# A change to a kernel

A Trainium2 kernel in raw Bass. Each change is traced through the code before it is run; then its result is given, and at the end why.

## The inputs

From the reference program:

~~~python
D_MODEL = 2048
BATCH = 1
SEQ = 256
DEPTH = 2
N_MIXERS = 3
EPS = 1e-6
Q_BLOCK = 128
MLSTM_HEADS = 8
MLSTM_DV = D_MODEL // MLSTM_HEADS
MLSTM_DQK = MLSTM_DV // 2
MLSTM_CHUNK = 128
MLSTM_CONV = 3
MLSTM_QK_CH = 2 * MLSTM_HEADS * MLSTM_DQK
MLSTM_COLS = MLSTM_QK_CH + 2 * MLSTM_HEADS * MLSTM_DV + 4 * MLSTM_HEADS
MLA_HEADS = D_MODEL // 128
MLA_NOPE = 128
MLA_ROPE = 64
MLA_DV = 128
MLA_KV_RANK = 512
ROPE_BASE = 10000.0
MLA_COLS = MLA_HEADS * (MLA_NOPE + MLA_ROPE) + MLA_KV_RANK + MLA_ROPE
DIL_GROUPS = ((128, 1), (512, 4), (2048, 16))
DIL_HEADS = D_MODEL // 256
DIL_DH = 128
DIL_COLS = len(DIL_GROUPS) * 3 * DIL_HEADS * DIL_DH
N_EXPERTS = 16
N_GROUPS = 4
EXPERTS_PER_GROUP = N_EXPERTS // N_GROUPS
TOP_K = 2
D_EXPERT = D_MODEL // 4
kernel_name = "hybrid_mlstm_mla_dilated_moe_encoder"
~~~

The reference program's inputs, by name, type and shape:

~~~text
x: float32 [1, 256, 2048]
norm_mix: float32 [2, 2048]
norm_ffn: float32 [2, 2048]
a_w_in: float32 [1, 2048, 6176]
a_conv_w: float32 [1, 3, 2048]
a_gate_b: float32 [1, 32]
a_out_norm: float32 [1, 2048]
a_w_out: float32 [1, 2048, 2048]
b_w_in: float32 [1, 2048, 3648]
b_kv_norm: float32 [1, 512]
b_w_ukv: float32 [1, 512, 4096]
b_q_norm: float32 [1, 192]
b_k_norm: float32 [1, 192]
b_w_out: float32 [1, 2048, 2048]
c_w_in: float32 [0, 2048, 9216]
c_q_norm: float32 [0, 3, 128]
c_k_norm: float32 [0, 3, 128]
c_w_out: float32 [0, 1024, 2048]
router_w: float32 [2048, 16]
router_b: float32 [16]
moe_w_gate: float32 [2, 16, 2048, 512]
moe_w_up: float32 [2, 16, 2048, 512]
moe_w_down: float32 [2, 16, 512, 2048]
~~~

## The kernel

This version passes the check below. Parts that the changes do not touch are left out, as marked.

~~~python
import concourse.bass as bass
from concourse import mybir
from contextlib import ExitStack
P = 128
D = 2048
SEQ = 256
NT = SEQ // P
DC = D // P
EPS = 1e-6
UNIT_K = 4
UNIT_C = 512
RING = 8
# ... lines 13 to 18 left out
HEADS_B = 16
NOPE = 128
ROPE = 64
HALF = ROPE // 2
DQ_B = NOPE + ROPE
DV_B = 128
RANK = 512
RC = RANK // P
Q_COLS = HEADS_B * DQ_B
N_EXP = 16
# ... lines 29 to 32 left out
PAIRS = N_EXP // 2
SLOTS = 64
EXTRA = SEQ // SLOTS - 1
OVER_PAIRS = EXTRA * (N_EXP // 2)
PAIR_UNITS = 24
LAYER_PAIRS = PAIRS + OVER_PAIRS
# ... lines 39 to 48 left out
V_MIX = 0
# ... lines 50 to 66 left out
PAIR_Q = 2 * DQ_B
# ... lines 68 to 84 left out
PLACE, TURN = places()
S_CKV = U_MOE0
S_PAIRS = S_CKV + 4
S_BOUT = S_PAIRS + 5 * (HEADS_B // 2)
S_ALL = S_BOUT + 16
# ... lines 90 to 95 stand in the diff
OUT_BANKS = (((6, 7), (0, 1), (2, 3), (0, 1)), ((6, 7), (4, 5), (1, 3), (0, 2)))
# ... lines 97 to 102 left out
    def __init__(self, eng, sem, base=0):
        self.eng, self.sem, self.base, self.n = eng, sem, base, 0
# ... lines 105 to 108 left out
def trunk(nc, w, out):
# ... lines 110 to 116 left out
    with ctx:
        def sb(name, shape, dt=f32):
            return ctx.enter_context(nc.sbuf_tensor(name, shape, dt))
        sems = {}
        def sem(name):
            if name not in sems:
                sems[name] = ctx.enter_context(nc.semaphore(name))
            return sems[name]
# ... lines 125 to 127 left out
        def at(name, offset, shape, dt=f32):
            return nc.alloc_sbuf_tensor_at(name, shape, dt, offset=offset)
        def sb(name, shape, dt=f32):
            n = 4
            for d in shape[1:]:
                n *= d
            offset, top[0] = top[0], top[0] + (n + 31) // 32 * 32
            assert top[0] <= nc.sbuf_usable_end, (name, top[0])
            return at(name, offset, shape, dt)
        X = sb("X", [P, NT, D])
        XN = sb("XN", [P, NT, D])
        XTH = sb("XTH", [P, DC, SEQ], f32r)
        over_at = top[0]
        XTL = sb("XTL", [P, DC, SEQ], f32r)
# ... lines 142 to 144 left out
        ring, LO = [], []
# ... lines 146 to 155 left out
        SSQ = sb("SSQ", [P, 8])
        FLAG = sb("FLAG", [P, 2], i32)
        SM = sb("SM", [P, 2, 8])
        SMA = sb("SMA", [P, 2, NT * HEADS_A])
        MPB = sb("MPB", [P, NT])
# ... lines 161 to 166 stand in the diff
        TRI = CON[:, C_TRI:C_TRI + P]
        ONES = CON[:, C_ONE:C_ONE + P]
        AREA_W = 13760
# ... lines 170 to 176 stand in the diff
            at_, views = 0, {}
            for name, shape in sizes:
                n = 1
                for s in shape:
                    n *= s
                v = whole[:, at_:at_ + n]
                if len(shape) == 2:
                    v = v.rearrange("p (a b) -> p a b", a=shape[0])
                if len(shape) == 3:
                    v = v.rearrange("p (a b c) -> p a b c", a=shape[0], b=shape[1])
                views[name] = v
                at_ += n
            assert at_ <= limit, at_
            return views
# ... lines 191 to 204 left out
        b_ = carve(AREA, 11704, [
# ... lines 206 to 212 stand in the diff
        def gate_types(v, y):
# ... lines 214 to 220 stand in the diff
            ("KEY", (NT, N_EXP)), ("G1", (NT * 4 * N_EXP,)), ("G2", (NT * 4 * N_EXP,)),
# ... lines 222 to 228 stand in the diff
        def pair_slots(v):
# ... lines 230 to 251 left out
        def vec(at, n=1):
            return VEC[:, ds(at, n)]
        def vec4(at):
            return VEC[:, at:at + 4].unsqueeze(2).broadcast_to([P, 4, P])
        def ps4(bank):
            return PS[:, bank, :].rearrange("p (a b) -> p a b", a=4)
# ... lines 258 to 272 left out
        def _(sp):
# ... lines 274 to 302 left out
            def experts(layer, base):
                wg, wu = gate_rows(layer)
                wd = down_rows(layer)
                def sources(i):
                    for q in range(4):
                        for m in (wg, wu):
                            for e in range(2):
                                yield m[2 * i + e, q]
                    for c in range(FC):
                        for e in range(2):
                            yield wd[2 * i + e, c]
                first = list(sources(0))
                if layer == 0:
                    sp.wait_ge(sem("xt_ready"), 8)
                else:
                    sp.wait_ge(sem("ot_ready"), 4)
                for k in range(2):
                    sp.dma_start(flat(EARLY_AT[k]), first[EARLY[k]]).then_inc(sem("early_loaded_0"), 16)
                for n, src in enumerate(first):
                    if n in EARLY[2:4]:
                        sp.wait_ge(used, base)
                        sp.dma_start(flat(EARLY_AT[n - EARLY[0]]), src).then_inc(sem("early_loaded_1"), 16)
                    elif n not in EARLY:
                        unit(base + n - (len(EARLY) if n > EARLY[-1] else 0), src)
                with sp.Fori(0, PAIRS - 1) as i:
                    for n, src in enumerate(sources(i + 1)):
                        unit(base - len(EARLY) + PAIR_UNITS + n, src, i, PAIR_UNITS)
# ... lines 330 to 342 left out
            for t in range(NT):
                sp.dma_start(X[:, t, :], w["x"][0, t * P:(t + 1) * P, :]).then_inc(sem(f"x_loaded_{t}"), 16)
# ... lines 345 to 349 left out
            for n, (b, k) in enumerate(HEAD_ORDER):
# ... lines 351 to 358 stand in the diff
                    unit(U_PAIRS + 5 * i + n, b_in[n][:, :, i * PAIR_Q:(i + 1) * PAIR_Q])
                unit(U_PAIRS + 5 * i + 4, ukv[:, :, i * UNIT_C:(i + 1) * UNIT_C])
            b_out = k_view(w["b_w_out"][0])
# ... lines 362 to 379 stand in the diff
                pool.memset(part[:, :, :].bitcast(f32), 0.0).then_inc(sem("wg_zeroed"), 1)
            pool.memset(GBC[:, :], 0.0).then_inc(sem("wg_zeroed"), 1)
            for g in range(4):
                pool.wait_ge(sem("x0_hi"), g + 1)
                o = (slice(None), slice(4 * g, 4 * g + 4), slice(0, P))
                pool.tensor_tensor(XTL[o], XNT[:, g, :, :], XTH[o], ALU.subtract).then_inc(sem("x0_low"), 1)
            for n in range(8):
                g, t = divmod(n, NT)
                pool.wait_ge(sem("xt_hi"), n + 1)
                pool.tensor_tensor(pair_slots(HTL[:, t, g, 0:4 * P]), pair_slots(a_["T"][:, t, :]),
# ... lines 390 to 396 stand in the diff
                                           XTH[:, 4 * g:4 * g + 4, :], ALU.subtract).then_inc(sem("ot_ready"), 1)
                pool.wait_ge(sem("routed"), l + 1)
                flag = pool.value_load(FLAG[0:1, l:l + 1], min_val=0, max_val=1)
# ... lines 400 to 410 left out
                                pool.dma_start(flat(OV[n % 4]), src).then_inc(sem(f"over_loaded_{l}_{n % 4}"), 16)
# ... lines 412 to 421 stand in the diff
                pe.matmul(out, l[0], r[1], start=False, stop=False)
                return pe.matmul(out, l[1], r[0], start=False, stop=last)
            def token_unit(s, banks, lhs, k0, first, last, i=0):
                pe.wait_ge(sem("lo_ready"), s + 1 + 8 * i)
                n = width(s)
                for kk in range(UNIT_K):
                    for t in range(NT):
                        part = (HI[s % 2][:, kk, 0:n], LO[PLACE[stream(s)]][:, kk, 0:n])
                        mm = three(PS[:, banks[t], 0:n], lhs(k0 + kk, t), part,
                                   first and kk == 0, last and kk == UNIT_K - 1)
                mm.then_inc(used, 1)
# ... lines 433 to 439 left out
            def router_side(l, free, before):
# ... lines 441 to 447 left out
                def logits(b):
                    for t in range(NT):
                        pe.wait_ge(sem("x_columns"), 8 * l + 2 * b + t + 1)
                        for c in range(4 * b, 4 * b + 4):
                            last = pe.matmul(PS[:, 6 + t, 0:N_EXP], XTF[l][:, c, t * P:(t + 1) * P], RW[:, c, :],
                                             start=(c == 0), stop=(c == DC - 1))
                    return last
# ... lines 455 to 467 stand in the diff
            pe.transpose(PS[:, 7, 128:144], ROWS2[:, :], IDENT[0:16, 0:16]).then_inc(sem("vectors_turned"), 1)
# ... lines 469 to 528 left out
            for h in range(HEADS_A):
# ... lines 530 to 539 left out
                    pe.wait_ge(sem("xt_tmp"), h - 1)
# ... lines 541 to 567 left out
                pe.wait_ge(sem("dt_ready"), h + 1)
# ... lines 569 to 575 stand in the diff
                        pe.wait_ge(sem("intra_ready"), 4 * h + j - 1)
# ... lines 577 to 587 left out
            pe.wait_ge(sem("intra_ready"), 4 * HEADS_A)
# ... lines 589 to 595 stand in the diff
            pe.wait_ge(sem("xt_tmp"), 8)
# ... lines 597 to 612 left out
            def route(l):
# ... lines 614 to 618 left out
# ... lines 619 to 624 stand in the diff
                    for g in range(4):
                        bank = 2 + g % 2
                        if g >= 2:
                            pe.wait_ge(sem(m + "xg_ready"), 4 * j + g - 1)
                        for k in range(4):
                            c = 4 * g + k
                            for t in range(NT):
# ... lines 632 to 641 stand in the diff
                            .then_inc(sem(m + "scattered"), 1)
                def pair(m, j, arrived, slot, consumed, following, prev, own, uncounted=()):
# ... lines 644 to 660 left out
                            pe.wait_ge(sem(m + "x_added"), 8 * j)
# ... lines 662 to 701 left out
                pair(m, LAYER_PAIRS * l, first_arrived,
                     lambda n: EARLY_AT[n - EARLY[0]] if n in EARLY else ring[PLACE[place(n)]], used, True, False, False, EARLY)
# ... lines 704 to 716 stand in the diff
                            gather(m, j + PAIRS + LAYER_PAIRS * l)
                            pair(m, j + PAIRS + LAYER_PAIRS * l,
# ... lines 719 to 741 stand in the diff
                    pe.wait_ge(sem("q_read"), 2 * i)
# ... lines 743 to 796 left out
            for i in range(N_PAIR):
# ... lines 798 to 801 left out
# ... lines 802 to 807 stand in the diff
                            last = pe.transpose(PS[:, 2 + t, c * P:(c + 1) * P], b_["CKV"][:, t, c * P:(c + 1) * P], IDENT)
# ... lines 809 to 813 left out
                if i:
# ... lines 815 to 821 stand in the diff
# ... lines 822 to 849 left out
        def _(act):
            load = act.dma_start
            load(CON[:, C_ID:C_ID + P], w["consts"][:, C_ID:C_ID + P]).then_inc(sem("consts_loaded"), 16)
            load(ROWS[V_MIX:V_MIX + 32, :], w["norm_mix"].rearrange("l (c p) -> (l c) p", p=P)).then_inc(sem("vectors_loaded"), 16)
            load(ROWS[V_FFN:V_FFN + 32, :], w["norm_ffn"].rearrange("l (c p) -> (l c) p", p=P)).then_inc(sem("vectors_loaded"), 16)
            load(ROWS[V_CONV:V_CONV + 48, :], w["a_conv_w"].rearrange("a k (c p) -> (a k c) p", p=P)).then_inc(sem("vectors_loaded"), 16)
            load(ROWS[V_KV:V_KV + 4, :], w["b_kv_norm"].rearrange("a (c p) -> (a c) p", p=P)).then_inc(sem("vectors_loaded"), 16)
            load(ROWS2, w["a_out_norm"].rearrange("a (c p) -> (a c) p", p=P)).then_inc(sem("vectors_loaded"), 16)
            def high(s):
                u, n = stream(s), width(s)
                unit_arrived(act, u)
# ... lines 861 to 881 stand in the diff
                act.activation(XTH[:, 4 * g:4 * g + 4, t * P:(t + 1) * P], XNT[:, n, :, :], ACT.Copy).then_inc(sem("x0_hi"), 1)
# ... lines 883 to 888 left out
            for t in range(NT):
                act.wait_ge(sem(f"x_loaded_{t}"), 16)
                if t:
                    act.wait_ge(sem("squares"), 1)
                act.activation(SQUARE, X[:, t, :], ACT.Square, accum_out=SSQ[:, t:t + 1]).then_inc(sem("squares"), 1)
            act.wait_ge(sem("means"), 1)
            act.activation(SSQ[:, 4:6], SSQ[:, 2:4], ACT.Sqrt).then_inc(sem("roots"), 1)
# ... lines 896 to 951 left out
                    act.wait_ge(sem("xt_tmp"), 2 * g + t + 1)
                    act.activation(head_slots(HTH, g, slice(t * P, (t + 1) * P)), pair_slots(a_["T"][:, t, :]), ACT.Copy)\
                        .then_inc(sem("xt_hi"), 1)
            for h in range(HEADS_A):
# ... lines 956 to 971 left out
                if h % 2:
                    act.wait_ge(sem("unit_used"), u + 2)
                    if h >= 3:
                        act.wait_ge(sem("xt_ready"), h - 1)
                    for t in range(NT):
                        act.activation(a_["OGS"][:, t, :], PS[:, 6 + t, :], ACT.Sigmoid,
                                       scale=SSQ[:, 6 + t:7 + t]).then_inc(sem("o_free"), 1)
# ... lines 979 to 990 left out
            def squares(l, free, before, b):
                for t in range(NT):
                    act.wait_ge(sem(free), before + 2 * b + t + 1)
# ... lines 994 to 1001 stand in the diff
                if n in (9, 10, 14):
# ... lines 1003 to 1011 stand in the diff
                for t in range(NT):
                    act.activation(XN[:, t, :].rearrange("p (q k j) -> p q k j", q=4, k=UNIT_K),
                                   X[:, t, :].rearrange("p (q j k) -> p q k j", q=4, k=UNIT_K), ACT.Copy,
                                   scale=SSQ[:, 6 + t:7 + t]).then_inc(sem("xn_ffn"), 1)
                def pair(m, j, products):
                    products(16)
                    act.activation(m_["SIG"], PS[:, 0, :], ACT.Sigmoid).then_inc(sem(m + "sig"), 1)
                    act.wait_ge(sem(m + "a_turned"), j + 1)
                    act.activation(m_["AT"], ps4(7), ACT.Copy).then_inc(sem(m + "at_ready"), 1)
                    for d in range(4):
                        if d < 3:
                            act.wait_ge(sem(m + "y_done"), 3 * j + d + 1)
                        else:
                            products(24)
                        if d == 0:
                            act.wait_ge(sem(m + "sct_ready"), j + 1)
                        act.activation(YH[:, d, :], PS[:, 4 + d, :], ACT.Copy, scale=m_["GS"])\
                            .then_inc(sem(m + "y_ready"), 1)
                with act.Fori(0, PAIRS) as i:
                    pair("m_", i + LAYER_PAIRS * l, lambda n: act.wait_ge(sem("unit_used"), base - len(EARLY) + PAIR_UNITS * i + n))
                flag = act.value_load(FLAG[0:1, l:l + 1], min_val=0, max_val=1)
                with act.If(flag > 0):
                    with act.Fori(0, EXTRA) as q:
                        with act.Fori(0, PAIRS) as i:
                            j = q * PAIRS + i
                            pair("m_", j + PAIRS + LAYER_PAIRS * l,
                                 lambda n: act.wait_ge(sem(f"over_free_{l}"), 4 + PAIR_UNITS * j + n))
                with act.Else():
                    act.drain()
                    for name, per in OVER_ACT:
# ... lines 1042 to 1067 stand in the diff
                act.activation(CKH[:, :, t * P:(t + 1) * P], b_["T"][:, t, :].rearrange("p (a b) -> p a b", a=4), ACT.Copy)\
                    .then_inc(sem("ckt_hi"), 1)
            def q_copy(i):
                act.wait_ge(sem("unit_used"), U_PAIRS + 5 * i + 4)
# ... lines 1072 to 1078 stand in the diff
                    act.activation(b_["KVP"][:, 2 * (i % 2) + t, :], PS[:, 4 + t, :], ACT.Copy).then_inc(sem("kv_read"), 1)
            def roots(i):
                act.wait_ge(sem("qk_means"), i + 1)
                act.activation(b_["RT"], b_["SS"], ACT.Sqrt).then_inc(sem("qk_roots"), 1)
            def heads_copy(i):
                for p in range(2):
                    act.wait_ge(sem("nope_turned"), 2 * i + p + 1)
                    act.activation(QKN[p], PS[:, 2 * p, :], ACT.Copy).then_inc(sem("nope_ready"), 1)
                act.wait_ge(sem("rope_turned"), i + 1)
                act.activation(QKR, PS[:, 1, :], ACT.Copy).then_inc(sem("rope_ready"), 1)
# ... lines 1089 to 1148 left out
            for b in range(4):
                if b < 3:
                    high(S_BOUT + 13 + b)
                squares(1, "bout_free", 0, b)
            rooted(1)
            experts(1, U_MOE1)
        @block.vector
        def _(dve):
            tt, ts, stt, red = dve.tensor_tensor, dve.tensor_scalar, dve.scalar_tensor_tensor, dve.tensor_reduce
            dve.wait_ge(sem("vectors_turned"), 1)
            dve.tensor_copy(VEC[:, 0:V_ROWS], PS[:, 7, 0:V_ROWS]).then_inc(sem("vec_ready"), 1)
# ... lines 1160 to 1186 stand in the diff
                tt(XNT[:, n, :, :], ps4(n), vec4(V_MIX + 4 * g), ALU.mult).then_inc(sem("x0_tmp"), 1)
            def first_low(g):
                dve.wait_ge(sem("x0_hi"), 4 + g + 1)
                o = (slice(None), slice(4 * g, 4 * g + 4), slice(P, 2 * P))
                tt(XTL[o], XNT[:, 4 + g, :, :], XTH[o], ALU.subtract).then_inc(sem("x1_low"), 1)
# ... lines 1192 to 1200 left out
            dve.wait_ge(sem("squares"), NT)
            ts(SSQ[:, 2:4], SSQ[:, 0:2], 1.0 / D, EPS, ALU.mult, ALU.add).then_inc(sem("means"), 1)
# ... lines 1203 to 1206 left out
            dve.wait_ge(sem("roots"), 1)
# ... lines 1208 to 1287 left out
            COLT, RSEL, Z, NS, DEN = (a_[n] for n in ("COLT", "RSEL", "Z", "NS", "DEN"))
# ... lines 1289 to 1308 left out
                    last.then_inc(sem("xn_ready"), 1)
            def heads_turned(g, banks):
                for t in range(NT):
                    dve.wait_ge(sem("turned"), 2 * g + t + 1)
                    tt(a_["T"][:, t, :].rearrange("p (a b) -> p a b", a=4), ps4(banks[t]), vec4(V_OUT + 4 * g), ALU.mult)\
                        .then_inc(sem("xt_tmp"), 1)
# ... lines 1315 to 1317 left out
            for h in range(HEADS_A):
# ... lines 1319 to 1365 left out
                for c in range(2):
                    last = stt(NS[:, c, 0:DV_A], xh[c], 1.0, xh[c], ALU.mult, ALU.mult,
                               accum_out=SMA[:, 0, 8 * c + h:8 * c + h + 1])
# ... lines 1369 to 1376 left out
            def add(l, free, until, b):
                dve.wait_ge(sem("unit_used"), until)
                for t in range(NT):
                    xs = X[:, t, UNIT_C * b:UNIT_C * (b + 1)]
                    tt(xs, PS[:, OUT_BANKS[l][b][t], :], xs, ALU.add).then_inc(sem(free), 1)
            def columns(l, gain, b):
                for t in range(NT):
# ... lines 1384 to 1395 stand in the diff
                dve.wait_ge(sem("router_loaded"), 32)
# ... lines 1397 to 1424 left out
                dve.drain().then_inc(sem("mask_ready"), 1)
# ... lines 1426 to 1431 left out
                red(G5[:, 4:5], PS[:, 1, NT * N_EXP:3 * N_EXP], AX.X, ALU.max)
                link(stt(KEY, pos, 1.0, MK, ALU.add, ALU.mult))
# ... lines 1434 to 1440 stand in the diff
                        for e in range(2):
                            last = ts(SEL[:, t, SLOTS * e:SLOTS * (e + 1)], CON[:, ds(C_IOTA + first, SLOTS)],
                                      KEY[:, t, ds(2 * i + e, 1)], None, ALU.is_equal)
                    last.then_inc(sem(m + "sel_ready"), 1)
                def select_again(m, j, i, first):
                    for t in range(NT):
                        for e in range(2):
# ... lines 1448 to 1459 stand in the diff
                        tt(m_["XG"][:, 4 * g:4 * g + 4, :], ps4(2 + g % 2),
                           VFF[:, l, 4 * g:4 * g + 4].unsqueeze(2).broadcast_to([P, 4, P]), ALU.mult)\
                            .then_inc(sem(m + "xg_ready"), 1)
                def pair(m, j, following, prev, own, i, first):
                    select_again(m, j, i, first)
                    if following:
                        select(m, j + 1, i + 1, first)
                    if prev:
                        added(m, j - 1)
                    dve.wait_ge(sem(m + "sig"), j + 1)
                    tt(m_["SIG"], PS[:, 0, :], m_["SIG"], ALU.mult).then_inc(sem(m + "a_ready"), 1)
                    dve.wait_ge(sem(m + "a_ready"), 2 * j + 1)
                    tt(m_["A"], PS[:, 1, :], m_["SIG"], ALU.mult).then_inc(sem(m + "a_ready"), 1)
                    if following:
                        gathered(m, j + 1)
                    dve.wait_ge(sem(m + "sel_turned"), j + 1)
                    for e in range(2):
                        dve.tensor_copy(m_["GS"][64 * e:64 * e + 64, :], PS[64 * e:64 * e + 64, 6, SEQ + e:SEQ + e + 1])
                    dve.tensor_copy(SCT[:, :], PS[:, 6, 0:SEQ]).then_inc(sem(m + "sct_ready"), 1)
                    for d in range(4):
                        dve.wait_ge(sem(m + "y_ready"), 4 * j + d + 1)
                        stt(YL[:, d, :], PS[:, 4 + d, :], m_["GS"], YH[:, d, :], ALU.mult, ALU.subtract)\
                            .then_inc(sem(m + "y_low"), 1)
                    if own:
                        added(m, j)
                m = "m_"
                first = LAYER_PAIRS * l
                dve.wait_ge(sem("gains_loaded"), 16)
                select(m, first, 0, 0)
                gathered(m, first)
# ... lines 1490 to 1499 stand in the diff
                            j = q * PAIRS + i + PAIRS + LAYER_PAIRS * l
                            first = (q + 1) * SLOTS
# ... lines 1502 to 1512 stand in the diff
            low(U_AOUT + 8)
# ... lines 1514 to 1521 left out
            columns(0, V_FFN, 2)
# ... lines 1523 to 1539 stand in the diff
            COS = CON[:, C_COS:C_COS + 2 * ROPE].rearrange("p (t r) -> p t r", t=NT)
            SIN = CON[:, C_SIN:C_SIN + 2 * ROPE].rearrange("p (t r) -> p t r", t=NT)
# ... lines 1542 to 1545 left out
            dve.wait_ge(sem("ckv_copied"), 2)
# ... lines 1547 to 1566 left out
            dve.wait_ge(sem("qk_gains"), 32)
# ... lines 1568 to 1576 left out
                dve.wait_ge(sem("q_read"), 2 * i + 2)
# ... lines 1578 to 1669 left out
# ... lines 1670 to 1678 stand in the diff
# ... lines 1679 to 1708 left out
~~~

## The check

Each version is built for the chip and then run in the instruction-level simulator with its race detector on. The run must end, and the outputs must be finite and agree with the reference within bounds. A version can fail by a data race, a semaphore race, a deadlock, NaN or inf, wrong values, a read of memory that it has not written, or a refusal by the build. The simulator fills memory that was never written with NaN and refuses most reads of bytes that still belong to an earlier tile. The race detector takes semaphore waits and drains, with what follows from them, as order. Queue order serves between TensorE's matmuls and transposes, except in the row-tile case below; on another engine it does not order a compute instruction's write after an earlier compute instruction's read, whatever the distance. It also counts as data races, when nothing orders them, two engines on one PSUM bank and 32-partition quadrant, reads included; two matmuls from different row tiles of one tiling mode into one bank and quadrant; and two Pool instructions in which different Q7 cores both read or both write the same 16 partitions, the cores being counted from each operand's start partition. A wait on an engine's compute instruction covers its earlier compute instructions. Most reads of SBUF or PSUM bytes last written under another tensor's name are refused, padding included.

## Change 1, to the kernel above

~~~diff
--- before.py
+++ after.py
@@ -90,6 +90,7 @@
 ROW = 40
 NORMS = ("n0", "n2")
 TURNS = ("h", "n2")
+N2_BANKS = (0, 4, 6, 2)
 OVER_PE = (("gathered", 4), ("a_turned", 1), ("sel_turned", 1), ("y_done", 3), ("scattered", 8))
 OVER_ACT = (("sig", 1), ("at_ready", 1), ("y_ready", 4))
 OVER_DVE = (("sel_ready", 1), ("xg_ready", 4), ("a_ready", 2), ("sct_ready", 1), ("x_added", 8), ("y_low", 4))
@@ -161,6 +162,7 @@
         ONES_R = sb("ONES_R", [64, P], f32r)
         RSB = sb("RSB", [P, SEQ])
         GBC = sb("GBC", [P, 2])
+        RST = sb("RST", [P, NT])
         SSB = sb("SSB", [P, NT, D // UNIT_C])
         PS = ctx.enter_context(nc.psum_tensor("PS", [P, 8, 512], f32))
         IDENT = CON[:, C_ID:C_ID + P]
@@ -170,7 +172,7 @@
         area_at = top[0]
         AREA = sb("AREA", [P, AREA_W])
         WGP = [at(f"WG_{n}", area_at + 4 * a, [P, DC, P], f32r) for n, a in (("hi", 4096), ("lo", 6144))]
-        WKRP = [at(f"WKR_{n}", area_at + 4 * a, [P, DC, ROPE], f32r) for n, a in (("hi", 7712), ("lo", 8736))]
+        WKRP = [at(f"WKR_{n}", area_at + 4 * a, [P, DC, ROPE], f32r) for n, a in (("hi", 10680), ("lo", 11704))]
         CKH = at("CKH", area_at + 4 * 11704, [P, RC, SEQ], f32r)
         CKL = at("CKL", area_at + 4 * 12728, [P, RC, SEQ], f32r)
         def carve(whole, limit, sizes):
@@ -206,7 +208,10 @@
             ("OT", (DC, SEQ)), ("KVP", (2 * NT, UNIT_C)), ("QP", (NT, PAIR_Q)), ("QG", (DQ_B,)), ("KG", (DQ_B,)),
             ("KR", (NT, ROPE)), ("KRT", (NT, ROPE)), ("KRR", (NT, ROPE)), ("SS", (8,)), ("RT", (8,)), ("RN", (8,)),
             ("HB", (3072,))])
-        b_.update(carve(AREA, DC * SEQ, [("CKV", (NT, RANK)), ("WKR", (DC, ROPE)), ("T", (2, 512)), ("JUNK", (RANK,))]))
+        b_.update(carve(AREA, DC * SEQ, [("CKV", (NT, RANK)), ("FREE", (DC, ROPE)), ("T", (2, 512)), ("JUNK", (RANK,))]))
+        b_["WKR"] = AREA[:, 9656:10680].rearrange("p (c n) -> p c n", c=DC)
+        b_["T4"] = AREA[:, 4608:6656].rearrange("p (a b) -> p a b", a=4)
+        KRX = AREA[0:ROPE, 7424:7680]
         XNT = XNF.rearrange("p (n a b) -> p n a b", n=8, a=4)
         DIAG = a_["R"].rearrange("p (t c) -> p t c", t=NT)
         SQUARE = a_["QKT"].rearrange("p a b -> p (a b)")[:, 0:D]
@@ -214,7 +219,7 @@
             return v.rearrange("p c (y d h) -> p c y d h", y=2, d=2)[:, :, y, :, 0:HEADS_A]
         HB = [XNF[:, 0:3072], b_["HB"]]
         SQ = XNF[:, 3072:4096]
-        m_ = carve(AREA, 9408, [
+        m_ = carve(AREA, 9392, [
             ("XT", (DC, SEQ)), ("SEL", (2, P)), ("SELG", (2, P)), ("XG", (DC, P)), ("SIG", (F,)), ("A", (F,)),
             ("AT", (FC, P)), ("GP", (NT, 2)), ("GS", (1,)),
             ("SC", (NT, N_EXP)), ("SR", (NT, N_EXP)), ("MK", (NT, N_EXP)), ("GATE", (NT, N_EXP)),
@@ -222,7 +227,7 @@
             ("G3", (NT * N_EXP,)), ("G4", (NT * N_EXP,)), ("G5", (NT * N_EXP,)), ("G6", (NT * N_EXP,))])
         EARLY_AT = [at(f"EARLY{s}", area_at + 4 * (9664 + 2048 * s), [P, UNIT_K, UNIT_C]) for s in range(2)] + HIN
         YH, YL = (at(f"Y_{n}", area_at + 4 * a, [P, 4, UNIT_C], f32r) for n, a in (("hi", 0), ("lo", 2048)))
-        SCT = at("SCT", area_at + 4 * 9408, [P, SEQ], f32r)
+        SCT = at("SCT", area_at + 4 * 9392, [P, SEQ], f32r)
         XTF = (XT0, m_["XT"])
         def head_slots(v, g, cols):
             return v[:, :, :].rearrange("p (y s) n -> p s y n", y=2)[:, 2 * g:2 * g + 2, :, cols]
@@ -351,8 +356,12 @@
                 unit(U_AOUT + n, a_out[k][:, :, ds(UNIT_C * b, UNIT_C)])
             experts(0, U_MOE0)
             b_in = k_view(w["b_w_in"][0])
+            sp.dma_start(b_["WKR"], w["b_w_in"][0].rearrange("(c p) n -> p c n", p=P)[:, :, Q_COLS + RANK:])\
+                .then_inc(sem("wkr_loaded"), 16)
             for n in range(4):
                 unit(U_CKV + n, b_in[n][:, :, Q_COLS:Q_COLS + RANK])
+            sp.dma_start(b_["QG"], w["b_q_norm"].broadcast_to([P, DQ_B])).then_inc(sem("qk_gains"), 16)
+            sp.dma_start(b_["KG"], w["b_k_norm"].broadcast_to([P, DQ_B])).then_inc(sem("qk_gains"), 16)
             ukv = w["b_w_ukv"][0].rearrange("(k p) c -> p k c", p=P)
             for i in range(HEADS_B // 2):
                 for n in range(4):
@@ -362,18 +371,13 @@
             for n, (b, k) in enumerate(OUT_ORDER):
                 unit(U_BOUT + n, b_out[k][:, :, ds(UNIT_C * b, UNIT_C)])
             experts(1, U_MOE1)
-            sp.wait_ge(sem("x_ready"), 2)
-            sp.dma_start(out.rearrange("b (t p) d -> p (b t) d", p=P), X[:, :, :]).then_inc(sem("stored"), 16)
-            sp.wait_ge(sem("stored"), 16)
+            for d in range(4):
+                sp.wait_ge(sem("x_final"), 8 + 2 * d + 2)
+                cols = slice(UNIT_C * d, UNIT_C * (d + 1))
+                sp.dma_start(out.rearrange("b (t p) d -> p (b t) d", p=P)[:, :, cols], X[:, :, cols]).then_inc(sem("stored"), 16)
+            sp.wait_ge(sem("stored"), 16 * 4)
         @block.gpsimd
         def _(pool):
-            def low_parts(tag, tmp):
-                for n in range(8):
-                    g, t = divmod(n, NT)
-                    pool.wait_ge(sem("xt_hi"), 8 * TURNS.index(tag) + n + 1)
-                    o = (slice(None), slice(4 * g, 4 * g + 4), slice(t * P, (t + 1) * P))
-                    pool.tensor_tensor(XTL[o], tmp[:, n % 2, :].rearrange("p (a b) -> p a b", a=4), XTH[o],
-                                       ALU.subtract).then_inc(sem("xt_ready"), 1)
             pool.dma_start(VFF[:, :, :].rearrange("p l (q k) -> p l q k", k=UNIT_K),
                            w["norm_ffn"].rearrange("l (q p k) -> p l q k", p=P, k=UNIT_K)).then_inc(sem("gains_loaded"), 16)
             for part in WGP:
@@ -390,7 +394,12 @@
                                    head_slots(HTH, g, slice(t * P, (t + 1) * P)), ALU.subtract).then_inc(sem("xt_ready"), 1)
             for l in range(2):
                 if l:
-                    low_parts("n2", b_["T"])
+                    for n in range(8):
+                        g, t = divmod(n, NT)
+                        pool.wait_ge(sem("xt_hi"), 8 + n + 1)
+                        o = (slice(None), slice(4 * g, 4 * g + 4), slice(t * P, (t + 1) * P))
+                        pool.tensor_tensor(XTL[o], b_["T4"][:, n % 4, :].rearrange("p (a b) -> p a b", a=4), XTH[o],
+                                           ALU.subtract).then_inc(sem("xt_ready"), 1)
                     for g in range(4):
                         pool.wait_ge(sem("ot_hi"), g + 1)
                         pool.tensor_tensor(XTL[:, 4 * g:4 * g + 4, :], b_["OT"][:, 4 * g:4 * g + 4, :],
@@ -412,10 +421,10 @@
         @block.tensor
         def _(pe):
             used = sem("unit_used")
-            def turn_tokens(g, t, bank):
+            def turn_tokens(v, g, t, bank):
                 for k in range(4):
                     c = 4 * g + k
-                    last = pe.transpose(PS[:, bank, k * P:(k + 1) * P], XN[:, t, c * P:(c + 1) * P], IDENT)
+                    last = pe.transpose(PS[:, bank, k * P:(k + 1) * P], v[:, t, c * P:(c + 1) * P], IDENT)
                 last.then_inc(sem("turned"), 1)
             def three(out, l, r, first, last):
                 pe.matmul(out, l[0], r[0], start=first, stop=False)
@@ -455,13 +464,6 @@
                 return turn, logits
             def chunks_ready(tag, n):
                 pe.wait_ge(sem("xt_ready"), 8 * TURNS.index(tag) + NT * (n + 1))
-            def few_columns(out, w_, n, t, tag):
-                for k in range(DC):
-                    if k % 4 == 0:
-                        pe.wait_ge(sem("xt_ready"), 8 * TURNS.index(tag) + NT * (k // 4) + t + 1)
-                    col = (slice(None), k, slice(t * P, (t + 1) * P))
-                    mm = three(out, (XTH[col], XTL[col]), [v[:, k, 0:n] for v in w_], k == 0, k == DC - 1)
-                return mm
             pe.wait_ge(sem("vectors_loaded"), 16 * 5)
             pe.wait_ge(sem("consts_loaded"), 16)
             pe.transpose(PS[:, 7, 0:V_ROWS], ROWS[0:V_ROWS, :], IDENT[0:V_ROWS, 0:V_ROWS])
@@ -569,7 +571,7 @@
                 if h % 2 == 0 and h:
                     for t in range(NT):
                         pe.wait_ge(sem("xn_ready"), h - 1 + t)
-                        turn_tokens(h // 2 - 1, t, 1 - t)
+                        turn_tokens(XN, h // 2 - 1, t, 1 - t)
                 for j in range(4):
                     d, c = divmod(j, 2)
                     if j >= 2:
@@ -589,7 +591,7 @@
             pe.wait_ge(sem("inter_read"), HEADS_A)
             for t in range(NT):
                 pe.wait_ge(sem("xn_ready"), 7 + t)
-                turn_tokens(3, t, 2 + t)
+                turn_tokens(XN, 3, t, 2 + t)
             for k in range(3, 8):
                 head_unit(k)
             turn(0)
@@ -619,6 +621,10 @@
                 pe.matmul(PS[:, 1, 2 * N_EXP:3 * N_EXP], ONES, MK[:, 0, :], start=True, stop=False)
                 pe.matmul(PS[:, 1, 2 * N_EXP:3 * N_EXP], ONES, MK[:, 1, :], start=False, stop=True)\
                     .then_inc(sem("positions"), 1)
+            def turn_final(g):
+                for t in range(NT):
+                    pe.wait_ge(sem("x_final"), 2 * g + t + 1)
+                    turn_tokens(X, g, t, N2_BANKS[g] + t)
             def experts(l, base):
                 def gather(m, j):
                     pe.wait_ge(sem(m + "sel_ready"), j + 1)
@@ -632,10 +638,12 @@
                                 last = pe.matmul(PS[:, bank, k * P:(k + 1) * P], XN[:, t, c * P:(c + 1) * P],
                                                  m_["SEL"][:, t, :], start=(t == 0), stop=(t == NT - 1))
                         last.then_inc(sem(m + "gathered"), 1)
-                def scatter(m, j, d):
+                def scatter(m, j, d, final=False):
                     pe.wait_ge(sem(m + "y_low"), 4 * j + d + 1)
                     for t in range(NT):
-                        if d > 0:
+                        if d > 0 and final:
+                            pe.wait_ge(sem("x_final"), 8 * l + 2 * d + t - 1)
+                        elif d > 0:
                             pe.wait_ge(sem(m + "x_added"), 8 * j + 2 * d + t - 1)
                         pe.matmul(PS[:, 2 + t, :], SCT[:, t * P:(t + 1) * P], YH[:, d, :], start=True, stop=False)
                         pe.matmul(PS[:, 2 + t, :], SCT[:, t * P:(t + 1) * P], YL[:, d, :], start=False, stop=True)\
@@ -704,13 +712,15 @@
                 later = base - len(EARLY) + PAIR_UNITS
                 def main(i, following):
                     pair(m, i + 1 + LAYER_PAIRS * l, lambda n: unit_arrived(pe, later + n, i),
-                         lambda n: ring[PLACE[later + n]], used, following, True, not following)
+                         lambda n: ring[PLACE[later + n]], used, following, True, False)
                 with pe.Fori(0, PAIRS - 2) as i:
                     main(i, True)
+                flag = pe.value_load(FLAG[0:1, l:l + 1], min_val=0, max_val=1)
                 main(PAIRS - 2, False)
-                m = "m_"
-                flag = pe.value_load(FLAG[0:1, l:l + 1], min_val=0, max_val=1)
+                ends = LAYER_PAIRS * l + PAIRS - 1
                 with pe.If(flag > 0):
+                    for d in range(4):
+                        scatter(m, ends, d)
                     with pe.Fori(0, EXTRA) as q:
                         with pe.Fori(0, PAIRS) as i:
                             j = q * PAIRS + i
@@ -719,23 +729,28 @@
                                  lambda n: pe.wait_ge(sem(f"over_loaded_{l}_{n % 4}"),
                                                       16 * (PAIR_UNITS // 4) * j + 16 * (n // 4 + 1)),
                                  lambda n: OV[n % 4], sem(f"over_free_{l}"), False, False, True)
+                    if l == 0:
+                        turn_final(0)
+                        turn_final(1)
                 with pe.Else():
+                    for d in range(4):
+                        scatter(m, ends, d, True)
+                        if l == 0 and d in (1, 2):
+                            turn_final(d - 1)
                     pe.drain()
                     for name, per in OVER_PE:
                         pe.sem_inc(sem(m + name), per * OVER_PAIRS)
             route(0)
             experts(0, U_MOE0)
-            for n in range(8):
-                g, t = divmod(n, NT)
-                if g == 0:
-                    pe.wait_ge(sem("xn_ready"), 8 + t + 1)
-                turn_tokens(g, t, n)
             for n in range(4):
                 chunks_ready("n2", n)
                 token_unit(S_CKV + n, (0, 1), XTP, UNIT_K * n, n == 0, n == 3)
+                if n < 2:
+                    turn_final(n + 2)
             pe.wait_ge(sem("few_lo"), 2)
-            for t in range(NT):
-                last = few_columns(PS[:, 4, t * ROPE:(t + 1) * ROPE], WKRP, ROPE, t, "n2")
+            for k in range(DC):
+                last = three(PS[0:ROPE, 4, 0:SEQ], [v[:, k, :] for v in WKRP], (XTH[:, k, :], XTL[:, k, :]),
+                             k == 0, k == DC - 1)
             last.then_inc(sem("krope_done"), 1)
             def q_unit(i, n):
                 if n == 0 and i:
@@ -802,6 +817,11 @@
                 if i >= 2:
                     values(i - 2)
                 if i == 0:
+                    pe.wait_ge(sem("krope_copied"), 1)
+                    for t in range(NT):
+                        last = pe.transpose(PS[:, 4, t * ROPE:(t + 1) * ROPE], KRX[:, t * P:(t + 1) * P],
+                                            IDENT[0:ROPE, 0:ROPE])
+                    last.then_inc(sem("krope_done"), 1)
                     pe.wait_ge(sem("ckv_normed"), 2)
                     for t in range(NT):
                         for c in range(RC):
@@ -815,7 +835,7 @@
                     score(i - 1)
                 else:
                     pe.wait_ge(sem("ckt_ready"), 2)
-                    pe.wait_ge(sem("krope_copied"), 1)
+                    pe.wait_ge(sem("krope_copied"), 2)
                 kv_unit(i)
             turn, logits = router_side(1, "bout_free", 0)
             pe.wait_ge(sem("q_read"), HEADS_B)
@@ -861,21 +881,6 @@
                 if s >= 2:
                     act.wait_ge(sem("unit_used"), stream(s - 2) + 1)
                 act.activation(HI[s % 2][:, :, 0:n], ring[PLACE[u]][:, :, 0:n], ACT.Copy).then_inc(sem("hi_ready"), 1)
-            def high_tokens(tag, tmp):
-                for n in range(8):
-                    g, t = divmod(n, NT)
-                    act.wait_ge(sem("xt_tmp"), 8 * TURNS.index(tag) + n + 1)
-                    act.activation(XTH[:, 4 * g:4 * g + 4, t * P:(t + 1) * P],
-                                   tmp[:, n % 2, :].rearrange("p (a b) -> p a b", a=4), ACT.Copy).then_inc(sem("xt_hi"), 1)
-            def norm(tag):
-                at = NORMS.index(tag)
-                act.wait_ge(sem("x_ready"), at)
-                for t in range(NT):
-                    if t:
-                        act.wait_ge(sem("squares"), NT * at + t)
-                    act.activation(XN[:, t, :], X[:, t, :], ACT.Square, accum_out=SSQ[:, t:t + 1]).then_inc(sem("squares"), 1)
-                act.wait_ge(sem("means"), 2 * at + 1)
-                act.activation(SSQ[:, 4:6], SSQ[:, 2:4], ACT.Sqrt).then_inc(sem("roots"), 1)
             def first_high(n):
                 t, g = divmod(n, 4)
                 act.wait_ge(sem("x0_tmp"), n + 1)
@@ -994,8 +999,8 @@
                     xs = (slice(None), t, slice(UNIT_C * b, UNIT_C * (b + 1)))
                     act.activation(XN[xs], X[xs], ACT.Square, accum_out=SSB[:, t, b:b + 1])\
                         .then_inc(sem("square_parts"), 1)
-            def rooted(l):
-                act.wait_ge(sem("means"), 2 * l + 2)
+            def rooted(n):
+                act.wait_ge(sem("means"), n + 2)
                 act.activation(SSQ[:, 4:6], SSQ[:, 2:4], ACT.Sqrt).then_inc(sem("roots"), 1)
             for n in range(5, 16):
                 high(U_AOUT + n)
@@ -1003,9 +1008,15 @@
                     squares(0, "aout_free", 0, (9, 10, 14).index(n))
             squares(0, "aout_free", 0, 3)
             rooted(0)
+            def final_high(g):
+                for t in range(NT):
+                    n = 2 * g + t
+                    act.wait_ge(sem("xt_tmp"), 8 + n + 1)
+                    act.activation(XTH[:, 4 * g:4 * g + 4, t * P:(t + 1) * P],
+                                   b_["T4"][:, n % 4, :].rearrange("p (a b) -> p a b", a=4), ACT.Copy).then_inc(sem("xt_hi"), 1)
             def experts(l, base):
                 act.wait_ge(sem("logits"), l + 1)
-                act.wait_ge(sem("ffn_norm"), l + 1)
+                act.wait_ge(sem("ffn_norm"), 2 * l + 1)
                 for t in range(NT):
                     act.activation(m_["SC"][:, t, :], PS[:, 6 + t, 0:N_EXP], ACT.Sigmoid, scale=SSQ[:, 6 + t:7 + t])\
                         .then_inc(sem("scores"), 1)
@@ -1042,26 +1053,34 @@
                         act.sem_inc(sem("m_" + name), per * OVER_PAIRS)
             experts(0, U_MOE0)
             high(S_CKV)
+            squares(0, "x_final", 0, 0)
+            final_high(0)
             high(S_CKV + 1)
-            norm("n2")
-            load(b_["WKR"], w["b_w_in"][0].rearrange("(c p) n -> p c n", p=P)[:, :, Q_COLS + RANK:]).then_inc(sem("wkr_loaded"), 16)
-            load(b_["QG"], w["b_q_norm"].broadcast_to([P, DQ_B])).then_inc(sem("qk_gains"), 16)
-            load(b_["KG"], w["b_k_norm"].broadcast_to([P, DQ_B])).then_inc(sem("qk_gains"), 16)
-            high_tokens("n2", b_["T"])
+            final_high(1)
             act.wait_ge(sem("wkr_loaded"), 16)
             act.activation(WKRP[0][:, :, :], b_["WKR"], ACT.Copy).then_inc(sem("few_hi"), 1)
+            squares(0, "x_final", 0, 1)
+            squares(0, "x_final", 0, 2)
             high(S_CKV + 2)
+            final_high(2)
+            squares(0, "x_final", 0, 3)
             high(S_CKV + 3)
+            final_high(3)
+            rooted(1)
             high(S_PAIRS)
             act.wait_ge(sem("unit_used"), U_CKV + 4)
+            act.wait_ge(sem("ffn_norm"), 2)
             for t in range(NT):
-                act.activation(b_["CKV"][:, t, :], PS[:, t, :], ACT.Copy).then_inc(sem("ckv_copied"), 1)
+                act.activation(b_["CKV"][:, t, :], PS[:, t, :], ACT.Copy, scale=RST[:, t:t + 1]).then_inc(sem("ckv_copied"), 1)
             high(S_PAIRS + 1)
             act.wait_ge(sem("krope_done"), 1)
-            act.activation(b_["KR"], PS[:, 4, 0:NT * ROPE].rearrange("p (t r) -> p t r", t=NT), ACT.Copy)\
-                .then_inc(sem("krope_copied"), 1)
+            act.activation(KRX, PS[0:ROPE, 4, 0:SEQ], ACT.Copy).then_inc(sem("krope_copied"), 1)
             act.wait_ge(sem("ckv_means"), 1)
             act.activation(SSQ[:, 4:6], SSQ[:, 2:4], ACT.Sqrt).then_inc(sem("ckv_roots"), 1)
+            act.wait_ge(sem("krope_done"), 2)
+            for t in range(NT):
+                last = act.activation(b_["KR"][:, t, :], PS[:, 4, t * ROPE:(t + 1) * ROPE], ACT.Copy, scale=RST[:, t:t + 1])
+            last.then_inc(sem("krope_copied"), 1)
             high(S_PAIRS + 2)
             for t in range(NT):
                 act.wait_ge(sem("ckt_tmp"), t + 1)
@@ -1072,7 +1091,8 @@
                 if i:
                     act.wait_ge(sem("qk_normed"), 2 * i)
                 for t in range(NT):
-                    act.activation(b_["QP"][:, t, :], PS[:, 6 + t, 0:PAIR_Q], ACT.Copy).then_inc(sem("q_read"), 1)
+                    act.activation(b_["QP"][:, t, :], PS[:, 6 + t, 0:PAIR_Q], ACT.Copy,
+                                   scale=RST[:, t:t + 1]).then_inc(sem("q_read"), 1)
             def kv_copy(i):
                 act.wait_ge(sem("unit_used"), U_PAIRS + 5 * i + 5)
                 for t in range(NT):
@@ -1160,27 +1180,19 @@
             dve.tensor_copy(VEC[:, V_OUT:V_ALL], PS[:, 7, 128:144]).then_inc(sem("vec_ready"), 1)
             dve.wait_ge(sem("vec_ready"), 2)
             link = Chain(dve, sem("vector_chain"))
-            def norm(tag):
-                at = NORMS.index(tag)
-                dve.wait_ge(sem("squares"), NT * (at + 1))
-                ts(SSQ[:, 2:4], SSQ[:, 0:2], 1.0 / D, EPS, ALU.mult, ALU.add).then_inc(sem("means"), 1)
-                dve.wait_ge(sem("roots"), 2 * at + 1)
-                link(dve.reciprocal(SSQ[:, 6:8], SSQ[:, 4:6]))
-                for t in range(NT):
-                    ts(XN[:, t, :], X[:, t, :], SSQ[:, 6 + t:7 + t], None, ALU.mult).then_inc(sem("xn_ready"), 1)
             def low(s):
                 u, n = stream(s), width(s)
                 dve.wait_ge(sem("hi_ready"), s + 1)
                 tt(LO[PLACE[u]][:, :, 0:n], ring[PLACE[u]][:, :, 0:n], HI[s % 2][:, :, 0:n], ALU.subtract)\
                     .then_inc(sem("lo_ready"), 1)
-            def turned(tag, gain, tmp):
-                for n in range(8):
-                    g, t = divmod(n, NT)
-                    dve.wait_ge(sem("turned"), 8 * TURNS.index(tag) + n + 1)
-                    if n >= 2:
-                        dve.wait_ge(sem("xt_ready"), 8 * TURNS.index(tag) + n - 1)
-                    tt(tmp[:, n % 2, :].rearrange("p (a b) -> p a b", a=4), ps4(n), vec4(gain + 4 * g), ALU.mult)\
-                        .then_inc(sem("xt_tmp"), 1)
+            def final_turned(g):
+                for t in range(NT):
+                    n = 2 * g + t
+                    dve.wait_ge(sem("turned"), 8 + n + 1)
+                    if n >= 4:
+                        dve.wait_ge(sem("xt_ready"), 8 + n - 3)
+                    tt(b_["T4"][:, n % 4, :].rearrange("p (a b) -> p a b", a=4), ps4(N2_BANKS[g] + t),
+                       vec4(V_MIX + 16 + 4 * g), ALU.mult).then_inc(sem("xt_tmp"), 1)
             def first_turned(n):
                 t, g = divmod(n, 4)
                 dve.wait_ge(sem("x0_turned"), n + 1)
@@ -1384,12 +1396,12 @@
                     dve.wait_ge(sem("x_turned"), 8 * l + 2 * b + t + 1)
                     tt(XTF[l][:, 4 * b:4 * b + 4, t * P:(t + 1) * P], ps4(4 + t), vec4(gain + 4 * b), ALU.mult)\
                         .then_inc(sem("x_columns"), 1)
-            def rooted(l):
-                dve.wait_ge(sem("square_parts"), 8 * (l + 1))
+            def rooted(n, out):
+                dve.wait_ge(sem("square_parts"), 8 * (n + 1))
                 link(red(SSQ[:, 0:2], SSB[:, :, :], AX.X, ALU.add))
                 ts(SSQ[:, 2:4], SSQ[:, 0:2], 1.0 / D, EPS, ALU.mult, ALU.add).then_inc(sem("means"), 1)
-                dve.wait_ge(sem("roots"), 2 * l + 2)
-                dve.reciprocal(SSQ[:, 6:8], SSQ[:, 4:6]).then_inc(sem("ffn_norm"), 1)
+                dve.wait_ge(sem("roots"), n + 2)
+                dve.reciprocal(out, SSQ[:, 4:6]).then_inc(sem("ffn_norm"), 1)
             def route(l):
                 SC, SR, MK, GATE, KEY = (m_[n] for n in ("SC", "SR", "MK", "GATE", "KEY"))
                 G1, G2, G3, G4, G5, G6 = (m_[f"G{n}"] for n in range(1, 7))
@@ -1434,7 +1446,7 @@
                 link(ts(KEY, KEY, -1.0, None, ALU.add))
                 ts(FLAG[:, l:l + 1], G5[:, 4:5], float(SLOTS), None, ALU.is_gt).then_inc(sem("routed"), 1)
                 dve.wait_ge(sem("routed"), l + 1)
-            def experts(l, done):
+            def experts(l):
                 SEL, SELG, KEY, GATE = m_["SEL"], m_["SELG"], m_["KEY"], m_["GATE"]
                 def select(m, j, i, first):
                     for t in range(NT):
@@ -1448,12 +1460,14 @@
                             ts(SELG[:, t, SLOTS * e:SLOTS * (e + 1)], CON[:, ds(C_IOTA + first, SLOTS)],
                                KEY[:, t, ds(2 * i + e, 1)], None, ALU.is_equal)
                     dve.tensor_copy(m_["GP"], GATE[:, :, ds(2 * i, 2)])
+                def add_block(m, j, d, counted):
+                    for t in range(NT):
+                        dve.wait_ge(sem(m + "scattered"), 8 * j + 2 * d + t + 1)
+                        xs = X[:, t, d * UNIT_C:(d + 1) * UNIT_C]
+                        tt(xs, PS[:, 2 + t, :], xs, ALU.add).then_inc(sem(counted), 1)
                 def added(m, j):
                     for d in range(4):
-                        for t in range(NT):
-                            dve.wait_ge(sem(m + "scattered"), 8 * j + 2 * d + t + 1)
-                            xs = X[:, t, d * UNIT_C:(d + 1) * UNIT_C]
-                            tt(xs, PS[:, 2 + t, :], xs, ALU.add).then_inc(sem(m + "x_added"), 1)
+                        add_block(m, j, d, m + "x_added")
                 def gathered(m, j):
                     for g in range(4):
                         dve.wait_ge(sem(m + "gathered"), 4 * j + g + 1)
@@ -1490,10 +1504,11 @@
                 pair(m, first, True, False, False, 0, 0)
                 with dve.Fori(1, PAIRS - 1) as i:
                     pair(m, i + first, True, True, False, i, 0)
-                pair(m, PAIRS - 1 + first, False, True, True, PAIRS - 1, 0)
-                m = "m_"
                 flag = dve.value_load(FLAG[0:1, l:l + 1], min_val=0, max_val=1)
+                pair(m, PAIRS - 1 + first, False, True, False, PAIRS - 1, 0)
+                ends = PAIRS - 1 + first
                 with dve.If(flag > 0):
+                    added(m, ends)
                     dve.drain().then_inc(sem(f"over_free_{l}"), 4)
                     with dve.Fori(0, EXTRA) as q:
                         with dve.Fori(0, PAIRS) as i:
@@ -1502,11 +1517,25 @@
                             select(m, j, i, first)
                             gathered(m, j)
                             pair(m, j, False, False, True, i, first)
+                    dve.drain().then_inc(sem("x_final"), 8)
+                    if l == 0:
+                        final_turned(0)
+                        low(S_CKV)
+                        final_turned(1)
+                        low(S_CKV + 1)
                 with dve.Else():
-                    dve.drain()
+                    for d in range(4):
+                        add_block(m, ends, d, "x_final")
+                        if l == 0 and d == 1:
+                            final_turned(0)
+                        if l == 0 and d == 2:
+                            low(S_CKV)
+                            final_turned(1)
+                    if l == 0:
+                        low(S_CKV + 1)
+                    dve.drain().then_inc(sem(m + "x_added"), 8)
                     for name, per in OVER_DVE:
                         dve.sem_inc(sem(m + name), per * OVER_PAIRS)
-                dve.drain().then_inc(sem(done), 1)
             for n in range(4, 8):
                 low(U_AOUT + n)
             add(0, "aout_free", U_AOUT + 7, 0)
@@ -1523,17 +1552,16 @@
             low(U_AOUT + 15)
             add(0, "aout_free", U_AOUT + 16, 3)
             columns(0, V_FFN, 3)
-            rooted(0)
+            rooted(0, SSQ[:, 6:8])
             route(0)
-            experts(0, "x_ready")
-            low(S_CKV)
-            low(S_CKV + 1)
-            norm("n2")
-            turned("n2", V_MIX + 16, b_["T"])
+            experts(0)
+            final_turned(2)
+            low(S_CKV + 2)
+            final_turned(3)
+            low(S_CKV + 3)
             dve.wait_ge(sem("few_hi"), 3)
             tt(WKRP[1][:, :, :], b_["WKR"], WKRP[0][:, :, :], ALU.subtract).then_inc(sem("few_lo"), 1)
-            low(S_CKV + 2)
-            low(S_CKV + 3)
+            rooted(1, RST[:, :])
             low(S_PAIRS)
             CKV, KR, KRT, KRR, QG, KG, SS, RN = (b_[n] for n in ("CKV", "KR", "KRT", "KRR", "QG", "KG", "SS", "RN"))
             QP, KVP = b_["QP"], b_["KVP"]
@@ -1670,9 +1698,9 @@
             low(S_BOUT + 15)
             add(1, "bout_free", U_BOUT + 16, 3)
             columns(1, V_FFN + 16, 3)
-            rooted(1)
+            rooted(2, SSQ[:, 6:8])
             route(1)
-            experts(1, "x_ready")
+            experts(1)
 _WEIGHTS = ["x", "norm_mix", "norm_ffn", "a_w_in", "a_conv_w", "a_gate_b", "a_out_norm", "a_w_out",
             "b_w_in", "b_kv_norm", "b_w_ukv", "b_q_norm", "b_k_norm", "b_w_out", "router_w", "router_b",
             "moe_w_gate", "moe_w_up", "moe_w_down"]
~~~

### Trace

1. Inventory, in diff order.
- `N2_BANKS` is added, and `RST` [P,2] in SBUF.
- WKRP moves to words 10680 and 11704. `WKR` moves to AREA 9656:10680. `T4` is AREA 4608:6656 and `KRX` is AREA rows 0:64, 7424:7680.
- The `m_` limit and SCT go from 9408 to 9392.
- SP now loads WKR, QG and KG, and stores X in four column blocks on `x_final`.
- Pool's low parts read `T4`, four slots deep.
- PE turns X itself by `turn_final`, drops `few_columns`, forms the key rope as [64,256] in bank 4, then transposes it.
- The last pair's scatter moves into If/Else.
- ACT replaces `norm` by `squares`, `rooted(1)` and `scale=RST`.
- DVE has `final_turned`, `add_block`, `rooted(n, out)` and `x_final`.

2. Layout. `m_` runs XT 0–4096, SEL to 4352, SELG to 4608, XG to 6656, SIG to 7168, A to 7680, AT to 8192, GP to 8196, GS to 8197, five 32-word tables to 8357, G1/G2 to 8613 and G3–G6 to 8741. That is below 9392. SCT is 9392–9648 and WKR starts at 9656, so a WKR load cannot hit a live SCT. RST is 8 bytes, padded to 32.

3. Does the WKR load hit EARLY0 (9664–11712)? EARLY is read only in pair 0, and SP's last expert units wait on `used` from much later PE work. That orders it. ACT writes WKR_hi after `wkr_loaded` and after `x_final` work; WKR_lo follows on DVE. CKH overlays WKR_lo, but ACT writes it after `krope_done` 2. Names hold: WKR, T4 and KRX are written and read as AREA, WKRP under its own names.

4. QG and KG occupy 6912–7296, over SIG and A of the last pair. SP issues them after `unit(U_CKV + 3)`. If the eight ring slots hold the last eight expert units, n = 16..23, then its slot was freed by a down product. That product needs AT, which follows `a_turned`, which follows both `a_ready` steps. The helper `unit` and `places()` are left out, but the main path fits.

5. The same loads on the overflow path: extra pairs write SIG and A again, take weights from OV and increment `over_free_l`, not `used`. SP does not wait for them. Should a count exceed 64, the QG/KG load would race and be overwritten. Does the checked input do that? Mean load is 256*2/16 = 32 against SLOTS = 64; the routing data is not printed. This stays a conditional hazard.

6. Scatter, no overflow, layer 0. d=0 writes banks 2,3 as before. d=1 waits `x_final` 1 and 2; d=2 waits 3 and 4; d=3 waits 5 and 6. DVE supplies 1,2 at block 0, 3,4 at block 1, 5,6 at block 2 and 7,8 at block 3. Layer 1 offsets by 8. In the overflow branch `added` gives `x_added`, and a drain gives `x_final` 8.

7. `x_added` totals: 7 pairs give 56, the Else drain gives 8, OVER_DVE gives 8*24 = 192. The sum is 256 = 8*32, the base of layer 1's first pair. Both branches agree.

8. Banks for the turns. g=0 uses 0,1, whose gate/up values DVE has read. g=1 uses 4,5 after `y_low` for d=0..2. g=2 uses 6,7 after all `y_low`; SCT, GS and AT copies precede those. g=3 uses 2,3 after `x_final` 7 and 8, the reads of the last scatter. The CKV unit writes 0,1 after `xt_ready` 10, which follows DVE's reads of both. No bank conflict shows.

9. Counts: `turned` reaches 8 in the heads, and `final_turned` waits 9..16. T4 slot reuse at n=4 waits `xt_ready` 9, so Pool has read slot 0. T4 overlays XG, whose last PE read precedes `scattered`.

10. Could the interleave deadlock? DVE: add 0, add 1, turn 0, add 2, low(S_CKV), turn 1, add 3, low(+1). ACT: high(S_CKV), squares 0, final_high 0, high(+1), final_high 1. Turn 0 needs PE after scatter 1, which needs only add 0. low(+1) needs final_high 0, which needs `xt_tmp` 10 from turn 0. Then token unit 0 runs, turn 2 waits `x_final` 6, and high(+2) waits for unit 0. Turn 3 follows token unit 1, whose low part is done. The order resolves.

11. Norm counts: `square_parts` 8, 16, 24 match `rooted` 0, 1, 2. `means` and `roots` reach 2, 3, 4 after the first 1, matching n+2. `ffn_norm` 1, 2, 3 matches 2l+1 for the experts and 2 for RST. ACT's square junk goes into XN after the last gather has been consumed. Scaling by RST after the product is the same value, since it is per token, and it covers CKV, KR and QP. The KV path takes normed CKV and needs no scale.

12. Key rope: lhsT [128,64], rhs [128,256], output 64 partitions by 256 columns, one bank. The transpose of [64,128] takes IDENT[0:64,0:64] and lands [128,64] in bank 4 after `krope_copied` 1. `kv_unit(0)` reuses bank 4 only after `krope_copied` 2.

13. Does DVE read KR too early? KR is now written after `ckv_roots`, where it used to come before. DVE's KR lines are left out. ACT's `ckt_hi` follows the KR write, and a wait on it covers earlier ACT instructions; whether DVE takes it first is not printed. KRT and KRR overlay KRX under the same question.

14. ACT now waits `krope_done` 2 before `high(S_PAIRS + 2)`, and PE posts it at i == 0 after four left-out lines. If those ran q units 0 to 2, this would hang. The old order already forbids all four, because `high(S_PAIRS + 3)` is not printed ahead of the `ckt_tmp` waits. Two units ahead fits the two high parts issued first, so no cycle can be shown.

15. Final store: waits 10, 12, 14, 16 on `x_final` match layer 1's blocks, columns are disjoint from later adds, and 64 is the full count of four DMAs.

16. Weighing: no printed line yields a certain fault. Ranked risks are the hidden KR read and q-unit order, then QG/KG under overflow. The riskiest new access is PE's turn of X into banks the experts used, closed by `pe.wait_ge(sem("x_final"), 2 * g + t + 1)` with the `y_low` waits. The forecast is a pass.

Verdict before the run: it passes the check (chance of passing: 71 in 100).

### Result

The version failed with a data race.

~~~text
RaceCondition: Single-core race (core 0)
WRITE(SSQ_82) without proper synchronization with prior op READ(SSQ_82) which is Activation instruction #495, but this WRITE is only synchronized with Activation instructions through #494.
Prior Instruction I-8769 : ACT Activation wait:S[means]>=3 out=[dt.float32@SSQ_82_set+4:[[8, 128], [1, 2]]] in=[dt.float32@SSQ_82_set+2:[[8, 128], [1, 2]], 0, 1, 0] func=ActivationFunctionType.Sqrt  update:S[roots]++1
Current Instruction I-10834 : DVE TensorScalarPtr wait:S[vector_chain]>=227 out=[dt.float32@SSQ_82_set+2:[[8, 128], [1, 2]]] in=[dt.float32@SSQ_82_set:[[8, 128], [1, 2]], 0.00048828125, 0.000001] op0=AluOpType.mult reverse0=False op1=AluOpType.add reverse1=False apply_transpose=False is_tensor_scalar_addr=False is_scalar_tensor_tensor=False is_tensor_tensor_scan=False negate_second_output=False  update:S[means]++1
~~~

## Trying a fix

The current instruction is DVE's `ts` into `SSQ[:, 2:4]` from `rooted(2, SSQ[:, 6:8])`; 0.00048828125 is 1/D. The prior one is ACT's Sqrt with `S[means]>=3`. `means` reaches 1 in the first norm, 2 in `rooted(0)`, 3 in DVE's `rooted(1, RST[:, :])` and 4 in `rooted(2, ...)`. The change made ACT's wait `n + 2` and renumbered DVE's last call to 2, but ACT's call before `experts(1, U_MOE1)` stayed `rooted(1)`. With the old `2 * l + 2` it waited for 4; now it waits for 3, reached before DVE's last write. Nothing orders that read against the write, and the root may come from stale means. Step 11 assumed matching numbers. The last Sqrt has to wait for 4; its call supplies that, since the formula suits the other two.

~~~diff
--- before.py
+++ after.py
@@ -1171,5 +1171,5 @@
                     high(S_BOUT + 13 + b)
                 squares(1, "bout_free", 0, b)
-            rooted(1)
+            rooted(2)
             experts(1, U_MOE1)
         @block.vector
~~~

ACT's last Sqrt now waits `means` 4, which only DVE's third `rooted` posts, and DVE then waits `roots` 4 from that Sqrt. ACT has posted all 24 `square_parts` by then, so no cycle arises. No count or space total changes. The run stopped before the second `experts`, so layer 1's `x_final` counts, the store in four blocks and the final values remain untried, but printed counts agree. A pass is likely. Chance of passing: 85 in 100.

The patched version passed the check.

The pass confirms that waiting for `means` 4 orders the last Sqrt after DVE's write, and that the second `experts` and the store in four blocks raise no further fault on the checked input; the patched version was not run on a chip. The patch cures the fault and gives up nothing of the change. It leaves the `QG` and `KG` loads as they are. Whether they wait for the overflow pairs rests on `unit` and `places()`, which are left out.

## Why change 1 failed

The deciding rule is in the Trainium skill's architecture overview: engines are ordered only by semaphores. Before the change, `2 * l + 2` with l = 1 protected this call. A chip could be harmed too: Sqrt may use the old contents, last the KV norm's means, and its `roots` increment still releases DVE's reciprocal, giving wrong layer 1 scales (not run).

The trace in hindsight. Step 11 went wrong: "`means` and `roots` reach 2, 3, 4 after the first 1, matching n+2". It assumed that ACT made DVE's three calls. The helper's new wait stood in the diff, and the unchanged ACT tail, `squares(1, "bout_free", 0, b)` followed by `rooted(1)`, in the printed kernel. Listing ACT's callers gives arguments 0, 1, 1 and waits 2, 3, 3. Step 16's "no printed line yields a certain fault" falls with it.

Step 5 named a second hazard, the `QG`/`KG` load over `SIG` and `A` on the overflow path. Neither run reports it, and the patch does not touch it. It exists if `unit` and `places()`, which are left out, let SP pass `unit(U_CKV + 3)` before the overflow pairs end. A wait of SP for `x_final` 8 before the two loads would order them: in the overflow branch that value comes only from DVE's drain after the extra pairs.

To carry over. When a change redefines a helper's argument and the semaphore value computed from it, list every call on each engine, unchanged ones outside the diff included, and compare the resulting waits with the producer's counts one by one.
